# A change to a kernel

A Trainium2 kernel in Tile. Each change is traced through the code before it is run; then its result is given, and at the end why.

## The reference

~~~python
import numpy as np
def setup_inputs():
    batch = 8
    seq_len = 2048
    n_heads = 8
    d_head = 64
    return {
        "x": np.random.randn(batch, seq_len, n_heads, d_head).astype(np.float32),
        "cos": np.random.randn(seq_len, d_head // 2).astype(np.float32),
        "sin": np.random.randn(seq_len, d_head // 2).astype(np.float32),
    }
def reference(x: np.ndarray, cos: np.ndarray, sin: np.ndarray) -> np.ndarray:
    x1 = x[..., : x.shape[-1] // 2]
    x2 = x[..., x.shape[-1] // 2 :]
    cos = cos[None, :, None, :]
    sin = sin[None, :, None, :]
    out1 = x1 * cos - x2 * sin
    out2 = x1 * sin + x2 * cos
    return np.concatenate([out1, out2], axis=-1)
import numpy as _np_drawn
_drawn = setup_inputs
def setup_inputs():
    _np_drawn.random.seed(90595198)
    return _drawn()
~~~

## The kernel

This version passes the check below.

~~~python
import dataclasses
from contextlib import ExitStack
import concourse.bass as bass
import concourse.tile as tile
from concourse import bass_utils, mybir
from concourse._compat import with_exitstack
@with_exitstack
def kernel_body(
    ctx: ExitStack,
    tc: tile.TileContext,
    x: bass.AP,
    cos: bass.AP,
    sin: bass.AP,
    out: bass.AP,
):
    nc = tc.nc
    keep = tc.keep_in_program_order
    f32 = mybir.dt.float32
    PSUM = bass.MemoryType.PSUM
    B, S, H, D = x.shape
    Dh = D // 2
    P = 128
    HD = H * D
    R = S // P
    ROW = R * HD
    UNIT = 4 * HD
    NBUF = 5
    C = 512
    last = B - 1
    xv = x.rearrange("b (q r) h d -> b q (r h d)", q=P)
    ov = out.rearrange("b (q r) h d -> b q (r h d)", q=P)
    cos_src = cos.rearrange("(q r) d -> q r d", q=P)
    sin_src = sin.rearrange("(q r) d -> q r d", q=P)
    pool = ctx.enter_context(tc.tile_pool(name="sb", bufs=1))
    psum = ctx.enter_context(tc.tile_pool(name="ps", bufs=1, space=PSUM))
    def sb(name, shape):
        return pool.tile([P] + shape, f32, tag=name, name=name)
    cos_sb = sb("cos_sb", [R, Dh])
    sin_sb = sb("sin_sb", [R, Dh])
    sgn = sb("sgn", [R, 2, Dh])
    eye = sb("eye", [P])
    neye = sb("neye", [P])
    xts = [sb(f"xt{i}", [ROW]) for i in range(NBUF)]
    RING = 18
    t2 = sb("t2", [RING * HD])
    t1 = psum.tile([P, 5 * HD], f32, tag="t1", name="t1")
    cos_ps = psum.tile([P, R, Dh], f32, tag="cp", name="cos_ps")
    sin_ps = psum.tile([P, R, Dh], f32, tag="sp", name="sin_ps")
    o = psum.tile([P, HD], f32, tag="o", name="o")
    class Count:
        def __init__(self, name):
            self.sem = nc.alloc_semaphore(name)
            self.n = 0
            self.known = {}
        def by(self, ins, engine, n=1):
            ins.then_inc(self.sem, n)
            self.n += n
            for count, v in known.get(engine, {}).items():
                self.known[count] = max(v, self.known.get(count, 0))
            told[(self, self.n)] = dict(self.known)
            return self, self.n
    told = {}
    known = {}
    def wait(engine, point):
        engine.wait_ge(point[0].sem, point[1])
        mine = known.setdefault(engine, {})
        for count, v in [point, *told.get(point, {}).items()]:
            mine[count] = max(v, mine.get(count, 0))
    crit = tc.tile_critical(no_gpsimd_drain=True)
    section = crit.__enter__()
    dve, prod, mm, act = (Count(n) for n in ("dve", "prod", "mm", "act"))
    pairs = [Count(f"pair{i}") for i in range(5)]
    landed = {}
    stored = {}
    read = [None] * RING
    def need(engine, *points):
        for count, v in points:
            if v > known.get(engine, {}).get(count, 0):
                wait(engine, (count, v))
    age = [0] * RING
    tiles = 0
    def place(n, late):
        nonlocal tiles
        at = min(range(RING - n + 1), key=lambda i: max(age[i : i + n]))
        tiles += 1
        age[at : at + n] = [tiles + late] * n
        before = {}
        for p in filter(None, read[at : at + n]):
            before[p[0]] = max(p[1], before.get(p[0], 0))
        return at, list(before.items())
    def load(b):
        parts = [(0, 4), (4, 4), (8, 8)] if b == 0 else [(0, R)]
        if b >= NBUF:
            for point in stored[b - NBUF]:
                wait(nc.sync, point)
        for lo, n in parts:
            cols = slice(lo * HD, (lo + n) * HD)
            ins = nc.sync.dma_start(out=xts[b % NBUF][:, cols], in_=xv[b, :, cols])
            point = Count(f"ld{b}_{lo}").by(ins, nc.sync, 16)
            for r in range(lo, lo + n):
                landed[(b, r)] = point
            if b == 0 and lo == 0:
                cos_in = Count("cos_in").by(nc.sync.dma_start(out=cos_sb, in_=cos_src), nc.sync, 16)
        return cos_in if b == 0 else None
    def store(b, lo, n, needs):
        engine = nc.sync if b == last else nc.scalar
        need(engine, *needs)
        cols = slice(lo * HD, (lo + n) * HD)
        ins = engine.dma_start(out=ov[b, :, cols], in_=xts[b % NBUF][:, cols])
        stored.setdefault(b, []).append(Count(f"st{b}_{lo}").by(ins, engine, 16))
    sin_in = Count("sin_in").by(nc.scalar.dma_start(out=sin_sb, in_=sin_src), nc.scalar, 16)
    cos_in = load(0)
    for b in range(1, NBUF):
        load(b)
    need(nc.gpsimd, prod.by(nc.gpsimd.memset(eye, 0.0), nc.gpsimd))
    eye_done = prod.by(
        nc.gpsimd.affine_select(
            out=eye,
            in_=eye,
            compare_op=mybir.AluOpType.not_equal,
            fill=1.0,
            base=0,
            pattern=[[-1, P]],
            channel_multiplier=1,
        ),
        nc.gpsimd,
    )
    wait(nc.scalar, sin_in)
    nsin_done = act.by(nc.scalar.mul(sgn[:, :, 0, :], sin_sb, -1.0), nc.scalar)
    wait(nc.scalar, cos_in)
    wait(nc.scalar, landed[(0, 0)])
    cos_done = act.by(nc.scalar.copy(cos_ps, cos_sb), nc.scalar)
    sgn_done = act.by(nc.scalar.copy(sgn[:, :, 1, :], sin_sb), nc.scalar)
    sin_done = act.by(nc.scalar.copy(sin_ps, sin_sb), nc.scalar)
    wait(nc.scalar, eye_done)
    neye_done = act.by(nc.scalar.mul(neye, eye, -1.0), nc.scalar)
    def repeat(table, n):
        dims = [table.ap[0][:], table.ap[1][:], [0, n]] + [d[:] for d in table.ap[2:]]
        return dataclasses.replace(table, ap=dims)
    def region(b, lo, n):
        return xts[b % NBUF][:, lo * HD : (lo + n) * HD]
    def products(at, n):
        return t2[:, at * HD : (at + n) * HD]
    def sines(b, lo, n, count, late):
        at, before = place(n, late)
        xt = region(b, lo, n)
        need(nc.gpsimd, *before, landed[(b, lo)])
        if (b, lo) == (0, 0):
            xu = xt.rearrange("p (g u d) -> p g u d", u=2, d=Dh)
            tu = products(at, n).rearrange("p (g u d) -> p g u d", u=2, d=Dh)
            for u, tab in ((1, sin_sb), (0, sgn[:, :, 0, :])):
                need(nc.gpsimd, sin_in if u else nsin_done)
                done = count.by(
                    nc.gpsimd.tensor_mul(
                        out=tu[:, :, u, :].rearrange("p (r h) d -> p r h d", h=H),
                        in0=xu[:, :, 1 - u, :].rearrange("p (r h) d -> p r h d", h=H),
                        in1=repeat(tab[:, lo : lo + n, :], H),
                    ),
                    nc.gpsimd,
                )
            need(nc.gpsimd, sin_done)
            return at, done
        x5 = xt.rearrange("p (r h u d) -> p r h u d", r=n, h=H, u=2)
        swapped = dataclasses.replace(
            x5, offset=x5.offset + Dh, ap=[d[:] for d in x5.ap[:3]] + [[-Dh, 2], x5.ap[4][:]]
        )
        out = products(at, n).rearrange("p (r h u d) -> p r h u d", r=n, h=H, u=2)
        ins = nc.gpsimd.tensor_mul(out=out, in0=swapped, in1=repeat(sgn[:, lo : lo + n], H))
        return at, count.by(ins, nc.gpsimd)
    def times(out, table, b, lo, n):
        return nc.vector.tensor_mul(
            out=out.rearrange("p (r k d) -> p r k d", r=n, d=Dh),
            in0=region(b, lo, n).rearrange("p (r k d) -> p r k d", r=n, d=Dh),
            in1=repeat(table[:, lo : lo + n, :], 2 * H),
        )
    t1_read = cos_done
    copied = neye_done
    turn = 0
    def on_vector(b, lo, n):
        nonlocal t1_read, turn
        pair = pairs[turn]
        turn = (turn + 1) % len(pairs)
        at, done = sines(b, lo, n, pair, 0)
        need(nc.vector, t1_read, landed[(b, lo)])
        wait(nc.vector, pair.by(times(t1[:, : n * HD], cos_ps, b, lo, n), nc.vector))
        t1_read = dve.by(
            nc.vector.tensor_add(out=region(b, lo, n), in0=t1[:, : n * HD], in1=products(at, n)),
            nc.vector,
        )
        read[at : at + n] = [t1_read] * n
        return t1_read
    def on_tensor(b, lo, n, crossed=False):
        nonlocal copied
        if crossed:
            at, before = place(n, n // 2)
            need(nc.vector, landed[(b, lo)], *before, sin_done)
            need(nc.vector, dve.by(times(products(at, n), sin_ps, b, lo, n), nc.vector))
        else:
            at, made = sines(b, lo, n, prod, n // 2)
            need(nc.vector, made)
        wait(nc.tensor, dve.by(times(region(b, lo, n), cos_ps, b, lo, n), nc.vector))
        xt, prods = region(b, lo, n), products(at, n)
        if crossed:
            xu, tu = (a.rearrange("p (g u d) -> p g u d", u=2, d=Dh) for a in (xt, prods))
            groups = [slice(j * 2 * H, (j + 1) * 2 * H) for j in range(n // 2)]
            work = [(xu[:, g, u], tu[:, g, 1 - u], eye if u else neye) for g in groups for u in range(2)]
        else:
            cols = [slice(j * HD, (j + 1) * HD) for j in range(n)]
            work = [(xt[:, c], prods[:, c], eye) for c in cols]
        for xj, tj, sign in work:
            wait(nc.tensor, copied)
            nc.tensor.matmul(o, eye, xj, start=True, stop=False)
            summed = mm.by(nc.tensor.matmul(o, sign, tj, start=False, stop=True), nc.tensor)
            wait(nc.scalar, summed)
            src = o.rearrange("p (g d) -> p g d", d=Dh) if crossed else o
            copied = act.by(nc.scalar.copy(xj, src), nc.scalar)
            read[at : at + n] = [summed] * n
        return copied
    PLANS = (
        "A4 A4 A4 A4",
        "C6 A5 A5",
        "B1 A5 A5 A5",
        "C6 A5 A5",
        "B1 A5 A5 A5",
        "B2 A5 A5 A4",
        "B1 A5 A5 A5",
        "B2 A5 A5 A4",
    )
    FIRST = [(0, 4), (4, 4), (8, 8)]
    LAST = [(0, 7), (7, 5), (12, 3), (15, 1)]
    wait(nc.tensor, eye_done)
    for b in range(B):
        plan, lo = [], 0
        for tile_ in PLANS[b].split():
            plan.append((tile_[0], lo, int(tile_[1])))
            lo += int(tile_[1])
        shares = {0: FIRST, last: LAST}.get(b, [(0, R)])
        done = {}
        for kind, lo, n in plan:
            point = on_vector(b, lo, n) if kind == "A" else on_tensor(b, lo, n, kind == "C")
            for r in range(lo, lo + n):
                done[r] = point
            while shares and all(r in done for r in range(shares[0][0], sum(shares[0]))):
                s0, sn = shares.pop(0)
                needs = {}
                for r in range(s0, s0 + sn):
                    count, v = done[r]
                    needs[count] = max(v, needs.get(count, 0))
                store(b, s0, sn, needs.items())
        if b + NBUF <= last:
            load(b + NBUF)
    for b in range(last + 1 - NBUF, last - 1):
        for point in stored[b]:
            wait(nc.sync, point)
    for engine in (nc.scalar, nc.gpsimd):
        engine.addr_align(128, offset=124)
    crit.__exit__(None, None, None)
    def behind(ins):
        info = mybir.DependencyInfo(mybir.DependencyClass.NoSync, mybir.DependencyReason.DATA)
        tc.add_manual_dep(keep(ins).ins, section.name, info, reason="behind the section")
    late = stored[last][-2][0].sem
    for engine in (nc.vector, nc.scalar, nc.gpsimd):
        behind(engine.wait_ge(late, engine.to_reg(16)))
        behind(engine.sem_inc(nc.alloc_semaphore(f"done_{engine.engine.name}"), 1))
    full = nc.sync.to_reg(16)
    for count, _ in stored[last - 1] + stored[last][::-1]:
        behind(nc.sync.wait_ge(count.sem, full))
    behind(nc.sync.sem_inc(nc.alloc_semaphore("done"), 1))
_INS = ['x', 'cos', 'sin']
_OUTS = [((8, 2048, 8, 64), 'float32')]
def kernel(**inputs):
    import numpy as _np
    import concourse.bacc as _bacc
    import concourse.tile as _tile
    from concourse import mybir as _mybir
    from concourse.bass_utils import run_bass_kernel_spmd as _run
    nc = _bacc.Bacc("TRN2", target_bir_lowering=False, num_devices=1)
    arrays, args = {}, []
    for name in _INS:
        a = _np.ascontiguousarray(inputs[name])
        if a.dtype.kind in "iu":
            a = a.astype(_np.int64)
        arrays[f"in_{name}_dram"] = a
        args.append(nc.dram_tensor(f"in_{name}_dram", a.shape, _mybir.dt.from_np(a.dtype), kind="ExternalInput").ap())
    for i, (shape, dtype) in enumerate(_OUTS):
        dt = _mybir.dt.from_np(_np.dtype(dtype))
        args.append(nc.dram_tensor(f"out_{i}_dram", shape, dt, kind="ExternalOutput").ap())
    with _tile.TileContext(nc) as tc:
        kernel_body(tc, *args)
    r = _run(nc, [arrays], core_ids=[0])
    got = tuple(r.results[0][f"out_{i}_dram"] for i in range(len(_OUTS)))
    return got[0]
~~~

## The check

Each version is built for the chip and then run in the instruction-level simulator with its race detector on. The run must end, and the outputs must be finite and agree with the reference within bounds. A version can fail by a data race, a semaphore race, a deadlock, NaN or inf, wrong values, a read of memory that it has not written, or a refusal by the build. The simulator fills memory that was never written with NaN and refuses most reads of bytes that still belong to an earlier tile. Tile gives a tile its slot at its first write; tiles of one tag take their slots in the order in which the code first writes them, while other ready work may be reordered; a deadlock over slots is found when the kernel is built. The race detector takes semaphore waits and drains, with what follows from them, as order. Queue order serves between TensorE's matmuls and transposes, except in the row-tile case below; on another engine it does not order a compute instruction's write after an earlier compute instruction's read, whatever the distance. It also counts as data races, when nothing orders them, two engines on one PSUM bank and 32-partition quadrant, reads included; two matmuls from different row tiles of one tiling mode into one bank and quadrant; and two Pool instructions in which different Q7 cores both read or both write the same 16 partitions, the cores being counted from each operand's start partition. A wait on an engine's compute instruction covers its earlier compute instructions. Most reads of SBUF or PSUM bytes last written under another tensor's name are refused, padding included.

## Change 1, to the kernel above

~~~diff
--- before.py
+++ after.py
@@ -35,8 +35,6 @@
     psum = ctx.enter_context(tc.tile_pool(name="ps", bufs=1, space=PSUM))
     def sb(name, shape):
         return pool.tile([P] + shape, f32, tag=name, name=name)
-    cos_sb = sb("cos_sb", [R, Dh])
-    sin_sb = sb("sin_sb", [R, Dh])
     sgn = sb("sgn", [R, 2, Dh])
     eye = sb("eye", [P])
     neye = sb("neye", [P])
@@ -47,6 +45,12 @@
     cos_ps = psum.tile([P, R, Dh], f32, tag="cp", name="cos_ps")
     sin_ps = psum.tile([P, R, Dh], f32, tag="sp", name="sin_ps")
     o = psum.tile([P, HD], f32, tag="o", name="o")
+    TAB = R * Dh
+    at = nc.sbuf_usable_end // 32 * 32 - 8 * TAB
+    cos_sb, sin_sb = (
+        nc.alloc_sbuf_tensor_at("tabs", [P, R, Dh], f32, offset=at + 4 * TAB * i).ap() for i in range(2)
+    )
+    ahead = nc.alloc_sbuf_tensor_at("tabs", [P, 3, R, Dh], f32, offset=at - 4 * TAB).ap()
     class Count:
         def __init__(self, name):
             self.sem = nc.alloc_semaphore(name)
@@ -66,8 +70,6 @@
         mine = known.setdefault(engine, {})
         for count, v in [point, *told.get(point, {}).items()]:
             mine[count] = max(v, mine.get(count, 0))
-    crit = tc.tile_critical(no_gpsimd_drain=True)
-    section = crit.__enter__()
     dve, prod, mm, act = (Count(n) for n in ("dve", "prod", "mm", "act"))
     pairs = [Count(f"pair{i}") for i in range(5)]
     landed = {}
@@ -99,18 +101,21 @@
             point = Count(f"ld{b}_{lo}").by(ins, nc.sync, 16)
             for r in range(lo, lo + n):
                 landed[(b, r)] = point
-            if b == 0 and lo == 0:
-                cos_in = Count("cos_in").by(nc.sync.dma_start(out=cos_sb, in_=cos_src), nc.sync, 16)
-        return cos_in if b == 0 else None
     def store(b, lo, n, needs):
         engine = nc.sync if b == last else nc.scalar
         need(engine, *needs)
         cols = slice(lo * HD, (lo + n) * HD)
         ins = engine.dma_start(out=ov[b, :, cols], in_=xts[b % NBUF][:, cols])
         stored.setdefault(b, []).append(Count(f"st{b}_{lo}").by(ins, engine, 16))
-    sin_in = Count("sin_in").by(nc.scalar.dma_start(out=sin_sb, in_=sin_src), nc.scalar, 16)
-    cos_in = load(0)
-    for b in range(1, NBUF):
+    def table(name, src, i):
+        ins = keep(nc.scalar.dma_start(out=ahead[:, i], in_=src))
+        tc.no_tile_sem_insts.add(ins.ins.name)
+        return Count(name).by(ins, nc.scalar, 16)
+    sin_in = table("sin_in", sin_src, 2)
+    cos_in = table("cos_in", cos_src, 1)
+    crit = tc.tile_critical(no_gpsimd_drain=True)
+    section = crit.__enter__()
+    for b in range(NBUF):
         load(b)
     need(nc.gpsimd, prod.by(nc.gpsimd.memset(eye, 0.0), nc.gpsimd))
     eye_done = prod.by(
~~~

### Trace

1. The diff, hunk by hunk.
 - Hunk 1 removes the pool tiles `cos_sb` and `sin_sb` (tags of those names, 2048 bytes per partition each).
 - Hunk 2 makes three raw SBUF tensors, all named `tabs`: `cos_sb`, `sin_sb` and the three-slot `ahead`. It binds an outer `at` and `TAB`.
 - Hunk 3 removes the section's entry from its old place.
 - Hunk 4 takes the cos DMA and the return value out of `load`. It adds a helper `table`, puts both table DMAs on the ScalarE queue ahead of the section, enters the section after them, and loops `load(b)` over all five buffers.

2. Addresses. `TAB = R * Dh` is 16 × 32 = 512 elements, so `4 * TAB` is 2048 bytes. With E the usable end rounded down to 32, `at` is E − 4096. `cos_sb` takes E−4096 to E−2048, and `sin_sb` takes E−2048 to E. `ahead` starts at `at - 4 * TAB` = E−6144 and has 3 × 2048 bytes, ending at E. Its slot 1 is E−4096 and its slot 2 is E−2048. `table("sin_in", sin_src, 2)` therefore fills exactly the bytes of `sin_sb`, and `table("cos_in", cos_src, 1)` exactly those of `cos_sb`. Nothing runs past E, and slot 0 is neither written nor read.

3. Do the pool's tiles reach these bytes? Per partition, `sgn` is 16×2×32×4 = 4096 and `eye` and `neye` are 512 each. The five `xt` buffers are 8192×4 = 32768 each, 163840 in all. `t2` is 18×512×4 = 36864. The sum is 205824 bytes. The Trainium skill's SBUF page gives about 208 KiB usable, 212992 bytes, so E−6144 would be 206848, which is 1024 above the pool's total, and the first written table byte is 3072 above it. The old pool needed 205824 + 4096 = 209920 and fitted, so whatever lies below the pool leaves at least 4096 bytes above the new pool total. The written tables take exactly those 4096. Only the unused slot 0 could touch the pool, by an overlap of ranges that nobody accesses. Whether the builder compares ranges is not shown; with a small base the room suffices even then.

4. Names. The check refuses most reads of bytes last written under another tensor's name. The DMA writes through `ahead`, and ScalarE and Pool read through `cos_sb` and `sin_sb`. All three carry the string `"tabs"`, so the name is common unless the allocator renames or rejects repeats, which the printed lines do not settle. This stays a residual risk.

5. Does Tile see a dependency between the DMAs and the section, and is one needed? The tables' order rests on `Count(name).by(ins, nc.scalar, 16)`, with Tile's own semaphore left off through `no_tile_sem_insts`. Needed waits: `wait(nc.scalar, sin_in)` stands before `nc.scalar.mul(sgn[:, :, 0, :], sin_sb, -1.0)`, and `wait(nc.scalar, cos_in)` before `nc.scalar.copy(cos_ps, cos_sb)`. The later copies of `sin_sb` into `sgn` and `sin_ps` follow on the same queue behind those waits. On Pool, the first `sines(0, 0, 4, ...)` runs u=1 with `sin_sb` after `need(nc.gpsimd, sin_in)`: Pool knows only `prod` and `landed[(0,0)]` by then, so a real wait for 16 is emitted. u=0 reads `sgn` after `nsin_done`. All later Pool products use `sgn`, and all VectorE products read PSUM tables. Every raw-table read is covered.

6. Semaphores. `sin_in` and `cos_in` each have their own semaphore, one DMA, and a wait for the full 16. The Trainium skill's DMA page says only the full 16 means that all data has landed. No increment is shared and nothing clears them, so no wait can be met by a different increment.

7. Could the DMAs be placed behind the section on ScalarE's queue? That would hang, since ScalarE waits on `sin_in` inside it. Both are passed through `keep`, which is `tc.keep_in_program_order`, both are traced before `crit.__enter__()`, and they depend on nothing earlier. They are ready first and carry the earlier program position. No line gives the section a reason to overtake them.

8. The removed return value. `return cos_in if b == 0 else None` is gone, and the old `cos_in = load(0)` is gone with it; the new `cos_in` comes from `table`. `for b in range(NBUF)` issues b = 0..4 with the same parts: b=0 gives `ld0_0`, `ld0_4`, `ld0_8`; b=4 gives one full-row load. `b >= NBUF` is false for all of them. Middle load b=5 still waits for `stored[0]`, three shares, and b=7 for `stored[2]`.

9. Does the lost Sync-queue position of the cos DMA carry a wait? The old DMA had none after it other than `cos_in`. `wait(nc.scalar, landed[(0, 0)])` remains before `cos_done`, so what `told` records for `cos_done` still includes `ld0_0`, `sin_in` and `cos_in`. VectorE's first `need(nc.vector, t1_read, ...)` inherits facts that are true.

10. Python scope and definition order. `table` uses `Count`, `keep`, `told` and `known`, all bound before its first call. The parameter `table` of `repeat` and `times` shadows it locally. The outer `at` is shadowed by local assignments in `place`, `sines`, `on_vector` and `on_tensor`. `section` is bound before `behind` uses it.

11. Operands. `ahead[:, i]` has shape [128, 16, 32], equal to `cos_src`. It is a ScalarE-queue HWDGE DMA, fp32 to fp32, with no cast. `tab[:, lo : lo + n, :]` on `sin_sb` gives three dims, so `repeat` yields [P, 4, 8, 32], matching its operand. PSUM is untouched: t1 takes five banks and three more hold `cp`, `sp` and `o`, eight in all.

12. Two writers of one SBUF byte: each table is written once, before every read, and never rewritten. Late stores and waits are unchanged.

13. Weighing. The riskiest access is the read of `cos_sb` and `sin_sb` through handles other than the one written. The waits on `sin_in` and `cos_in` order it, the offsets coincide exactly, and the shared name `tabs` covers ownership. What remains is the allocator's treatment of repeated names and overlapping ranges. The forecast is a pass.

Verdict before the run: it passes the check (chance of passing: 76 in 100).

### Result

The version read memory that it had not written, or went out of bounds.

~~~text
RuntimeError: Attempt to read data for sbuf tensor tabs_75 (id: 16) accessed memory that's potentially conflicting with
  - tabs_76 (line 53, id: 17)
~~~

## Why change 1 failed

Another version passed the same check. Against the failing version (the hunks that bear on the fault; one other is left out):

~~~diff
--- before.py
+++ after.py
@@ -35,6 +35,8 @@
     psum = ctx.enter_context(tc.tile_pool(name="ps", bufs=1, space=PSUM))
     def sb(name, shape):
         return pool.tile([P] + shape, f32, tag=name, name=name)
+    cos_sb = sb("cos_sb", [R, Dh])
+    sin_sb = sb("sin_sb", [R, Dh])
     sgn = sb("sgn", [R, 2, Dh])
     eye = sb("eye", [P])
     neye = sb("neye", [P])
@@ -45,12 +47,6 @@
     cos_ps = psum.tile([P, R, Dh], f32, tag="cp", name="cos_ps")
     sin_ps = psum.tile([P, R, Dh], f32, tag="sp", name="sin_ps")
     o = psum.tile([P, HD], f32, tag="o", name="o")
-    TAB = R * Dh
-    at = nc.sbuf_usable_end // 32 * 32 - 8 * TAB
-    cos_sb, sin_sb = (
-        nc.alloc_sbuf_tensor_at("tabs", [P, R, Dh], f32, offset=at + 4 * TAB * i).ap() for i in range(2)
-    )
-    ahead = nc.alloc_sbuf_tensor_at("tabs", [P, 3, R, Dh], f32, offset=at - 4 * TAB).ap()
     class Count:
         def __init__(self, name):
             self.sem = nc.alloc_semaphore(name)
@@ -97,25 +95,22 @@
                 wait(nc.sync, point)
         for lo, n in parts:
             cols = slice(lo * HD, (lo + n) * HD)
-            ins = nc.sync.dma_start(out=xts[b % NBUF][:, cols], in_=xv[b, :, cols])
+            ins = nc.sync.dma_start(out=xts[b % NBUF][:, cols], in_=xv[last - b, :, cols])
             point = Count(f"ld{b}_{lo}").by(ins, nc.sync, 16)
             for r in range(lo, lo + n):
                 landed[(b, r)] = point
+            if b == 0 and lo == 0:
+                cos_in = Count("cos_in").by(nc.sync.dma_start(out=cos_sb, in_=cos_src), nc.sync, 16)
+        return cos_in if b == 0 else None
     def store(b, lo, n, needs):
         engine = nc.sync if b == last else nc.scalar
         need(engine, *needs)
         cols = slice(lo * HD, (lo + n) * HD)
-        ins = engine.dma_start(out=ov[b, :, cols], in_=xts[b % NBUF][:, cols])
+        ins = engine.dma_start(out=ov[last - b, :, cols], in_=xts[b % NBUF][:, cols])
         stored.setdefault(b, []).append(Count(f"st{b}_{lo}").by(ins, engine, 16))
-    def table(name, src, i):
-        ins = keep(nc.scalar.dma_start(out=ahead[:, i], in_=src))
-        tc.no_tile_sem_insts.add(ins.ins.name)
-        return Count(name).by(ins, nc.scalar, 16)
-    sin_in = table("sin_in", sin_src, 2)
-    cos_in = table("cos_in", cos_src, 1)
-    crit = tc.tile_critical(no_gpsimd_drain=True)
-    section = crit.__enter__()
-    for b in range(NBUF):
+    sin_in = Count("sin_in").by(nc.scalar.dma_start(out=sin_sb, in_=sin_src), nc.scalar, 16)
+    cos_in = load(0)
+    for b in range(1, NBUF):
         load(b)
     need(nc.gpsimd, prod.by(nc.gpsimd.memset(eye, 0.0), nc.gpsimd))
     eye_done = prod.by(
~~~

The fault is one of ownership. `cos_sb` and `sin_sb` are two raw tensors at E−4096 and E−2048, where E is the usable end rounded down to 32. `ahead` is a third tensor of 6144 bytes from E−6144, so its slots 1 and 2 are the same bytes. The table DMAs write `ahead[:, i]` with i = 2 and 1; ScalarE and Pool then read through `sin_sb` and `cos_sb`.

The rule comes from the check: most reads of bytes last written under another tensor's name are refused. The message shows that the shared string "tabs" became `tabs_75` and `tabs_76`. Line 53, counted from the hunk header, is the `ahead` allocation. `tabs_75` is likely `sin_sb`: it is allocated just before `ahead`, and the first table read is `nc.scalar.mul(sgn[:, :, 0, :], sin_sb, -1.0)`.

The passing version restores pool tiles `cos_sb` and `sin_sb` and sends the DMAs straight into them, so writer and reader are one tensor. That removes the aliasing itself.

Only the checker objects, as far as the code shows: the offsets coincide exactly, and the waits on `sin_in` and `cos_in` stand before the reads. The Trainium skill's DMA page says that the full 16 means the data has landed. A chip run of this version: not run.

The trace in hindsight. Step 4 reached the right place and left it open: "so the name is common unless the allocator renames or rejects repeats". Step 13 then stated that open point as settled, although its next sentence still listed the treatment of repeated names as remaining: "the shared name `tabs` covers ownership". No printed line supports the assumption that one string makes one tensor.

The printed code pointed the other way. Each `alloc_sbuf_tensor_at` call makes its own tensor with its own shape and offset, three in all, and the check refuses most reads across tensors. `dma_start(out=ahead[:, i], in_=src)` is the only write to these bytes, and no line writes through `cos_sb` or `sin_sb`. The message gives the tensors separate ids, 16 and 17.

The space sum of 205824 bytes in step 3, the addresses in step 2 and the waits in step 5 recount correctly. They show that the data would be in place and ordered, which is a different question from whose tensor holds it.

To carry over. Where a change writes SBUF bytes through one raw allocation and reads them through another at the same offset, treat them as two tensors under this check even if both are given the same name string.
